# A change to a kernel

A Trainium2 kernel in Tile. Each change is traced through the code before it is run; then its result is given, and at the end why.

## The inputs

From the reference program:

~~~python
D_MODEL = 1024
BATCH = 1
SEQ = 1024
DEPTH = 2
N_A = DEPTH // 2
N_B = DEPTH - N_A
CHUNK = 128
D_GATE = D_MODEL
N_GROUPS = 8
GROUP_DIM = D_GATE // N_GROUPS
N_HEADS = 8
HEAD_DIM = 64
V_DIM = 2 * HEAD_DIM
QK_WIDTH = N_HEADS * 2 * HEAD_DIM
V_WIDTH = N_HEADS * V_DIM
Q_BLOCK = 128
D_FF = int(math.ceil(8 * D_MODEL / 3 / 256) * 256)
EPS = 1e-6
kernel_name = "yoco_gmlp_diffattn_alibi_swiglu"
_drawn_inputs = setup_inputs
def setup_inputs(seed: int = 0) -> dict:
    key = jax.random.key(seed)
    ks = jax.random.split(key, 20)
    f32 = jnp.float32
    def w(k, shape, fan_in):
        return jax.random.normal(k, shape, f32) * (fan_in ** -0.5)
    def gain(k, shape):
        return 1.0 + 0.05 * jax.random.normal(k, shape, f32)
    return {
        "x": jax.random.normal(ks[0], (BATCH, SEQ, D_MODEL), f32),
        "a_norm": gain(ks[1], (N_A, D_MODEL)),
        "a_w_in": w(ks[2], (N_A, D_MODEL, 2 * D_GATE), D_MODEL),
        "a_v_norm": gain(ks[3], (N_A, D_GATE)),
        "a_w_sp": w(ks[4], (N_A, N_GROUPS, CHUNK, CHUNK), CHUNK),
        "a_b_sp": 1.0 + 0.1 * jax.random.normal(ks[5], (N_A, N_GROUPS, CHUNK), f32),
        "a_w_out": w(ks[6], (N_A, D_GATE, D_MODEL), D_GATE),
        "ffn_norm": gain(ks[7], (DEPTH, D_MODEL)),
        "ffn_w_gu": w(ks[8], (DEPTH, D_MODEL, 2 * D_FF), D_MODEL),
        "ffn_w_down": w(ks[9], (DEPTH, D_FF, D_MODEL), D_FF),
        "kv_norm": gain(ks[10], (D_MODEL,)),
        "kv_w": w(ks[11], (D_MODEL, QK_WIDTH + V_WIDTH), D_MODEL),
        "b_norm": gain(ks[12], (N_B, D_MODEL)),
        "b_w_q": w(ks[13], (N_B, D_MODEL, QK_WIDTH), D_MODEL),
        "b_lambda": 0.1 * jax.random.normal(ks[14], (N_B, 4, HEAD_DIM), f32),
        "b_subln": gain(ks[15], (N_B, V_DIM)),
        "b_w_o": w(ks[16], (N_B, V_WIDTH, D_MODEL), V_WIDTH),
        "final_norm": gain(ks[17], (D_MODEL,)),
    }
def setup_inputs(seed=0):
    import zlib
    import numpy as np
    out = dict(_drawn_inputs(seed))
    spreads = {}
    factors = {'b_norm': 2.912}
    for name, (base, spread) in spreads.items():
        noise = np.random.default_rng([zlib.crc32(name.encode()), seed]).standard_normal(out[name].shape)
        drawn = base * np.exp(spread * noise) if base else spread * noise
        out[name] = __import__('jax').numpy.asarray(drawn.astype(out[name].dtype))
    for name, factor in factors.items():
        out[name] = (out[name] * factor).astype(out[name].dtype)
    return out
~~~

## The kernel

This version passes the check below. Parts that the changes do not touch are left out, as marked.

~~~python
import math
from contextlib import ExitStack
import concourse.bass as bass
import concourse.tile as tile
from concourse import mybir
from concourse.masks import make_identity
from concourse._compat import with_exitstack
F32 = mybir.dt.float32
F32R = mybir.dt.float32r
BF16 = mybir.dt.bfloat16
AF = mybir.ActivationFunctionType
ALU = mybir.AluOpType
PSUM = bass.MemoryType.PSUM
P = 128
D = 1024
S = 1024
KD = D // P
NT = S // P
FF = 2816
NF = FF // P
H = 8
EPS = 1e-6
BIG = 3.0e38
MANUAL = {mybir.EngineType.PE}
LAM_INIT = 0.8 - 0.6 * math.exp(-0.3 * 1)
@with_exitstack
def trunk(ctx, tc, out, x, a_norm, w_in, gv, w_spT, b_sp, w_out, ffn_norm, w_gu, w_down,
          kv_norm, w_k, w_v, b_norm, w_q, b_lambda, b_subln, w_o, final_norm):
    nc = tc.nc
    V, A, G, T = nc.vector, nc.scalar, nc.gpsimd, nc.tensor
    def pool(stack, name, bufs=1, **kw):
        return stack.enter_context(tc.tile_pool(name=name, bufs=bufs, reuse_waits="tile", **kw))
    def right(stack, name, bufs=1):
        return pool(stack, name, bufs, side="right")
    const = ctx.enter_context(tc.tile_pool(name="const", bufs=1))
    sm = pool(ctx, "small", 4)
    xs = pool(ctx, "xs", 8)
    ident = const.tile([P, P], F32, name="ident")
    make_identity(nc, ident)
    mhalf = const.tile([P, 1], F32, name="mhalf")
    V.memset(mhalf, -0.5)
    junk = const.tile([P, D], BF16, name="junk")
    def col(ap, n, name):
        t = const.tile([P, n], F32, name=name)
        G.dma_start(out=t, in_=ap)
        return t
    def bcast(p, ap, name, n=D, **kw):
        t = p.tile([P, n], F32, name=name, **kw)
        G.dma_start(out=t, in_=ap.partition_broadcast(P))
        return t
    def new_x(src=None):
        ts = []
        for t in range(NT):
            ts.append(xs.tile([P, D], F32, name="x", tag="xs"))
            if src is not None:
                nc.sync.dma_start(out=ts[t], in_=src[t])
        return ts
    def rstd_of(ss, scale, name):
        m = sm.tile([P, 1], F32, name=name + "_m", tag="s_m")
        V.tensor_scalar(m, ss, scale, EPS, ALU.mult, ALU.add)
        r = sm.tile([P, 1], F32, name=name + "_r", tag="s_r")
        G.tensor_tensor(r, m, mhalf, op=ALU.pow)
        return r
    def rms(xt, hn, gain):
        ss = sm.tile([P, 1], F32, name="ss", tag="s_ss")
        A.activation(junk, xt, AF.Square, accum_out=ss)
        r = rstd_of(ss, 1.0 / D, "rms")
        if gain is None:
            V.tensor_scalar(hn, xt, r, None, ALU.mult)
        else:
            V.scalar_tensor_tensor(hn, xt, r, gain, ALU.mult, ALU.mult)
    def split(hi, lo, src):
        A.copy(hi, src)
        V.tensor_tensor(lo, src, hi.bitcast(F32), op=ALU.subtract)
    def transpose4(trp, src):
        ps = trp.tile([P, 4, P], F32, name="tr")
        for k in range(4):
            T.transpose(ps[:, k], src[:, k * P:(k + 1) * P], ident)
        return ps
    def split_T(trp, src, hi, lo, t):
        c = slice((t % 4) * P, (t % 4) * P + P)
        for j in range(2):
            ps = transpose4(trp, src[:, j * 512:j * 512 + 512])
            split(hi[:, 4 * j:4 * j + 4, c], lo[:, 4 * j:4 * j + 4, c], ps)
    def new_hT(hp):
        hi, lo = [], []
        for h in range(2):
            hi.append(hp.tile([P, KD, 512], F32R, name="hT_hi", tag="hT"))
            lo.append(hp.tile([P, KD, 512], F32R, name="hT_lo", tag="hT"))
        return hi, lo
    class Pieces:
        def __init__(self, raw_pool, raw_tag, w_pools, pattern):
            self.raw, self.raw_tag, self.w, self.pattern, self.n = raw_pool, raw_tag, w_pools, pattern, 0
        def __call__(self, ap, gain=None):
            raw = self.raw.tile([P, 1024], F32, name="raw", tag=self.raw_tag)
            nc.sync.dma_start(out=raw, in_=ap)
            if gain is not None:
                v = raw.rearrange("p (k c) -> p k c", k=gain.shape[1])
                G.tensor_tensor(v, v, gain, op=ALU.mult)
            p = self.w[self.pattern[self.n % len(self.pattern)]]
            self.n += 1
            hi = p.tile([P, 1024], F32R, name="w_hi")
            lo = p.tile([P, 1024], F32R, name="w_lo")
            split(hi, lo, raw)
            return hi, lo
    def mm3(ps, terms):
        n = len(terms)
        for i, ((ah, al), (bh, bl)) in enumerate(terms):
            T.matmul(ps, ah, bh, start=(i == 0), stop=False)
            T.matmul(ps, ah, bl, start=False, stop=False)
            T.matmul(ps, al, bh, start=False, stop=(i == n - 1))
    def proj_rows(mmp, hT, get_piece, ncb, post):
        hi, lo = hT
        for cb in range(ncb):
            ws = [get_piece(cb, kp) for kp in range(4)]
            for t in range(NT):
                h, c = t // 4, slice((t % 4) * P, (t % 4) * P + P)
                ps = mmp.tile([P, 512], F32, name="mm")
                terms = []
                for k in range(KD):
                    wh, wl = ws[k // 2]
                    cs = slice((k % 2) * 512, (k % 2) * 512 + 512)
                    terms.append(((hi[h][:, k, c], lo[h][:, k, c]), (wh[:, cs], wl[:, cs])))
                mm3(ps, terms)
                post(cb, t, ps)
    x_v = x.rearrange("(t p) d -> t p d", p=P)
    out_v = out.rearrange("(t p) d -> t p d", p=P)
    xscr = [tc.dram_tile([NT, P, D], F32, name=f"xscr{i}") for i in range(4)]
    ascr = [tc.dram_tile([NF, P, S], F32, name=f"ascr{i}") for i in range(2)]
    vscr = tc.dram_tile([H, P, NT, 2 * P], F32R, name="vscr")
    oscr = tc.dram_tile([2, P, H, S], F32R, name="oscr")
    def ffn_up(xt, layer, ascr, xscr):
        with ExitStack() as st:
            b_t4 = pool(st, f"gT4{layer}")
            op = pool(st, f"gs{layer}", 2)
            sp = pool(st, f"gS{layer}")
            raw1 = pool(st, f"graw1{layer}")
            w1 = pool(st, f"gw1{layer}", 2)
            raw0 = pool(st, f"graw0{layer}")
            b_11 = pool(st, f"gB11{layer}")
            b_21 = pool(st, f"gB21{layer}")
            gp = pool(st, f"ggain{layer}")
            b_t3 = right(st, f"gT3{layer}")
            b_22 = right(st, f"gB22{layer}")
            b_t2 = right(st, f"gT2{layer}")
            b_t1 = right(st, f"gT1{layer}")
            mmp = pool(st, f"gmm{layer}", 2, space=PSUM)
            trp = pool(st, f"gtr{layer}", 2, space=PSUM)
            hi, lo = {}, {}
            for n, p in (("B11", b_11), ("B21", b_21), ("T1", b_t1), ("T2", b_t2), ("B22", b_22), ("T3", b_t3), ("T4", b_t4)):
                hi[n] = p.tile([P, 4, 512], F32R, name=n + "h")
                lo[n] = p.tile([P, 4, 512], F32R, name=n + "l")
            gb = bcast(gp, ffn_norm[layer], "gb")
            def put(n, t, src):
                c = slice((t % 4) * P, (t % 4) * P + P)
                split(hi[n][:, :, c], lo[n][:, :, c], transpose4(trp, src))
            left, rest = slice(0, 512), slice(512, 1024)
            for t in range(NT):
                nc.sync.dma_start(out=xscr[t], in_=xt[t])
                rms(xt[t], xt[t], gb)
                if t < 4:
                    put("B11", t, xt[t][:, left])
                    put("B21", t, xt[t][:, rest])
                else:
                    p = xt[t - 4]
                    V.tensor_tensor(p[:, left], xt[t][:, left], p[:, left], op=ALU.subtract)
                    put("T1", t, p[:, left])
                    V.tensor_tensor(p[:, left], xt[t][:, rest], p[:, left], op=ALU.subtract)
                    put("T2", t, p[:, left])
            n_w, n_raw = [0], [0]
            def weight(src):
                i = n_w[0]
                n_w[0] += 1
                if i < 8 or i % 7 < 2:
                    w = w1.tile([P, 2, 4, P], F32R, name="wg")
                else:
                    w = xs.tile([P, 2, 4, P], F32R, name="wg", tag="xs")
                split(w[:, 0], w[:, 1], src)
                return w
            def product(ps, w, b, start):
                for k in range(4):
                    T.matmul(ps, w[:, 0, k], hi[b][:, k], start=start and k == 0, stop=False, skip_group_check=not start)
                    T.matmul(ps, w[:, 0, k], lo[b][:, k], start=False, stop=False, skip_group_check=not start)
                    T.matmul(ps, w[:, 1, k], hi[b][:, k], start=False, stop=k == 3, skip_group_check=not start)
            def unit(j, gu, res):
                raw = (raw1 if n_raw[0] % 2 else raw0).tile([P, 2, 2, 4, P], F32, name="graw")
                n_raw[0] += 1
                nc.sync.dma_start(out=raw.rearrange("p a b k c -> p (a b k c)"), in_=w_gu[layer, j, gu])
                a11, a12, a21, a22 = raw[:, 0, 0], raw[:, 0, 1], raw[:, 1, 0], raw[:, 1, 1]
                s = {n: sp.tile([P, 4, P], F32, name=n) for n in ("S1", "S2", "S3", "S4")}
                G.tensor_tensor(s["S1"], a21, a22, op=ALU.add)
                G.tensor_tensor(s["S2"], s["S1"], a11, op=ALU.subtract)
                G.tensor_tensor(s["S4"], a12, s["S2"], op=ALU.subtract)
                G.tensor_tensor(s["S3"], a11, a21, op=ALU.subtract)
                X = mmp.tile([P, 512], F32, name="X")
                Y = mmp.tile([P, 512], F32, name="Y")
                Z = mmp.tile([P, 512], F32, name="Z")
                def snap(name, src):
                    r = op.tile([P, 512], F32, name=f"{name}{gu}", bufs=2 - gu)
                    A.copy(r, src)
                    return r
# ... lines 202 to 209 left out
                yield
                product(X, weight(s["S3"]), "T3", False)
                V.tensor_tensor(c22, c22, X, op=ALU.add)
                product(Z, weight(s["S4"]), "B22", False)
                V.tensor_tensor(c12, c12, Z, op=ALU.add)
                product(X, weight(a22), "T4", False)
                res += [c11, c12, X, c22]
            def gate(g):
                c11, c12, X, c22 = g
                c21 = op.tile([P, 512], F32, name="c210")
                for c in (c11, c22, c12):
                    A.activation(c, c, AF.Silu)
                A.activation(c21, X, AF.Silu)
                return c11, c12, c21, c22
            def finish(j, g, u):
                c11, c12, c21, c22 = g
                d11, d12, X, d22 = u
                for c, d, ch, h in ((c11, d11, j, 0), (c22, d22, j + NF // 2, 1), (c12, d12, j, 1), (c21, X, j + NF // 2, 0)):
                    V.tensor_tensor(c, c, d, op=ALU.mult)
                    nc.sync.dma_start(out=ascr[ch, :, h * 512:h * 512 + 512], in_=c)
            g, u = [], []
            first = [unit(0, 0, g), unit(0, 1, u)]
            for f in first:
                next(f)
            for t in range(4, NT):
                p = xt[t - 4]
                put("B22", t, xt[t][:, rest])
                G.tensor_tensor(xt[t][:, left], xt[t][:, rest], xt[t][:, left], op=ALU.subtract)
                put("T3", t, xt[t][:, left])
                G.tensor_tensor(p[:, rest], p[:, rest], p[:, left], op=ALU.subtract)
                put("T4", t, p[:, rest])
            for _ in first[0]:
                pass
            gg = gate(g)
            for _ in first[1]:
                pass
            finish(0, gg, u)
# ... lines 247 to 254 left out
    def ffn_down(layer, ascr, xscr, finish):
        with ExitStack() as st:
            d23 = right(st, f"d23{layer}", 2)
            cp = right(st, f"comb{layer}", 5)
            d01 = right(st, f"d01{layer}", 2)
            dz = right(st, f"dz{layer}", 1)
            psp = [pool(st, f"dps{i}{layer}", 1, space=PSUM) for i in range(2)]
            step_of = [0]
            half = NF // 2
            def load(js):
                rs = []
                for _ in js:
                    p = (d01, d01, d23, d23, dz)[step_of[0] % 5]
                    step_of[0] += 1
                    rs.append(p.tile([P, 10, 512], F32, name="draw"))
                for part in range(2):
                    for r, j in zip(rs, js):
                        c, b = j + part * half, 4 * part
                        nc.sync.dma_start(out=r[:, b:b + 4:2], in_=ascr[c].rearrange("p (h c) -> p h c", h=2))
                        nc.sync.dma_start(out=r[:, b + 1:b + 4:2], in_=w_down[layer, c].rearrange("p (h c) -> p h c", h=2))
                return rs
            def sums(r, which):
                A11, B11, A21, B12, A12, B21, A22, B22, S, T1 = (r[:, i] for i in range(10))
                if which == 0:
                    V.tensor_tensor(S, A21, A22, op=ALU.add)
                    V.tensor_tensor(T1, B12, B11, op=ALU.subtract)
                    G.tensor_tensor(A21, A11, A21, op=ALU.subtract)
                    G.tensor_tensor(B12, B22, B12, op=ALU.subtract)
                elif which == 1:
                    V.tensor_tensor(A11, S, A11, op=ALU.subtract)
                    V.tensor_tensor(B11, B22, T1, op=ALU.subtract)
                elif which == 2:
                    V.tensor_tensor(S, A12, A11, op=ALU.subtract)
                else:
                    G.tensor_tensor(B22, B21, B11, op=ALU.subtract)
            def product(ps, rs, pair, a_first, start, tile_outer=False):
                n = len(rs)
                ops = []
                for r in rs:
                    h = cp.tile([P, 2, 512], F32R, name="ch")
                    l = cp.tile([P, 2, 512], F32R, name="cl")
                    A.copy(h, r[:, pair:pair + 2])
                    V.tensor_tensor(l, r[:, pair:pair + 2], h.bitcast(F32), op=ALU.subtract)
                    ops.append((h, l))
                a, b = (0, 1) if a_first else (1, 0)
                order = [(i, m) for i in range(n) for m in range(4)]
                if tile_outer:
                    order = [(i, m) for m in range(4) for i in range(n)]
                for i, m in order:
# ... lines 304 to 307 left out
                    T.matmul(ps[m], l[:, a, c], h[:, b], start=False, stop=i == n - 1, skip_group_check=not start)
            def add(ps, half, cb):
                for m in range(4):
                    d = xt[half * 4 + m][:, cb * 512:cb * 512 + 512]
                    V.tensor_tensor(d, d, ps[m], op=ALU.add)
            four = lambda p: [p.tile([P, 512], F32, name=f"d{m}") for m in range(4)]
            xt = None
            j0 = 0
            for g, n in enumerate((2, 3, 3, 3)):
# ... lines 317 to 322 left out
                X = four(px)
                product(X, rs, 0, True, True)
                add(X, 0, 0)
                Z = four(pz)
# ... lines 327 to 340 left out
                Y = four(pz)
# ... lines 342 to 348 left out
                product(X, rs, 6, True, False, tile_outer=last)
                add(X, 1, 0)
                if last:
                    for t in range(4, 8):
                        finish(xt, t)
            return xt
    with ExitStack() as front:
        hp = right(front, "hT0", 4)
        mmp = pool(front, "mm0", 4, space=PSUM)
        trp = pool(front, "tr0", 2, space=PSUM)
        hT = new_hT(hp)
        uz = ([], [])
        with ExitStack() as st:
            gp = pool(st, "gmlp")
            tp = pool(st, "gtmp", 2)
            wp = [pool(st, "w0", 6)]
            rawp = pool(st, "raw0", 3)
            scp = pool(st, "sc0", 2, space=PSUM)
            piece = Pieces(rawp, "raw", wp, (0,))
            gb = bcast(gp, a_norm, "gb_a")
            for t in range(NT):
                xt = tp.tile([P, D], F32, name="x_in")
                nc.sync.dma_start(out=xt, in_=x_v[t])
                hn = tp.tile([P, D], F32, name="hn")
                rms(xt, hn, gb)
                split_T(trp, hn, hT[0][t // 4], hT[1][t // 4], t)
            gvb = bcast(gp, gv, "gvb")
            bsp = col(b_sp, H, "bsp")
            wsp_raw = rawp.tile([P, 1024], F32, name="raw")
            nc.sync.dma_start(out=wsp_raw, in_=w_spT)
            for g in range(H):
                gs = slice(g * P, g * P + P)
                G.affine_select(out=wsp_raw[:, gs], in_=wsp_raw[:, gs], pattern=[[1, P]],
                                compare_op=ALU.is_ge, fill=0.0, base=0, channel_multiplier=-1)
            sp_h = gp.tile([P, 1024], F32R, name="sp_h")
            sp_l = gp.tile([P, 1024], F32R, name="sp_l")
            split(sp_h, sp_l, wsp_raw)
            e = new_x()
            def spatial(h):
                for g in range(H):
                    gs = slice(g * P, g * P + P)
                    vh = tp.tile([P, 4, P], F32R, name="vh")
                    vl = tp.tile([P, 4, P], F32R, name="vl")
                    for j in range(4):
                        split(vh[:, j], vl[:, j], e[4 * h + j][:, gs])
                    ps = scp.tile([P, 512], F32, name="sc")
                    mm3(ps, [((sp_h[:, gs], sp_l[:, gs]),
                              (vh.rearrange("p j c -> p (j c)"), vl.rearrange("p j c -> p (j c)")))])
                    for j in range(4):
                        A.activation(e[4 * h + j][:, gs], ps[:, j * P:(j + 1) * P], AF.Identity, bias=bsp[:, g:g + 1])
            def post_in(cb, t, ps):
                cs = slice((cb % 2) * 512, (cb % 2) * 512 + 512)
                if cb < 2:
                    A.activation(e[t][:, cs], ps, AF.Gelu_apprx_tanh)
                    if cb == 1:
                        st6 = sm.tile([P, 2, 6], F32, name="st6")
                        for j in range(2):
                            V.bn_stats(st6[:, j], e[t][:, j * 512:(j + 1) * 512])
                        mv = sm.tile([P, 2], F32, name="mv")
                        V.bn_aggr(mv, st6)
                        r = rstd_of(mv[:, 1:2], 1.0, "ln")
                        V.tensor_scalar(e[t], e[t], mv[:, 0:1], r, ALU.subtract, ALU.mult)
                        G.tensor_tensor(e[t], e[t], gvb, op=ALU.mult)
                        if t % 4 == 3:
                            spatial(t // 4)
                else:
                    u = tp.tile([P, 512], F32, name="u")
                    A.activation(u, ps, AF.Gelu_apprx_tanh)
                    V.tensor_tensor(e[t][:, cs], e[t][:, cs], u, op=ALU.mult)
                    if cb == 3 and t % 4 == 3:
                        for n in range(2):
                            uz[n].append(hp.tile([P, KD, 512], F32R, name=f"uz{n}", tag="hT"))
                        for tt in range(t - 3, t + 1):
                            split_T(trp, e[tt], uz[0][tt // 4], uz[1][tt // 4], tt)
            in_order = (2, 3, 0, 1)
            proj_rows(mmp, hT, lambda cb, kp: piece(w_in[in_order[cb], kp]), 4, post_in)
        def add_to(xt):
            def post(cb, t, ps):
                cs = slice(cb * 512, cb * 512 + 512)
                V.tensor_tensor(xt[t][:, cs], xt[t][:, cs], ps, op=ALU.add)
            return post
        with ExitStack() as st:
            wp = [pool(st, "w1", 6)]
            piece = Pieces(pool(st, "raw1", 2), "raw", wp, (0,))
            xt = new_x(x_v)
            proj_rows(mmp, uz, lambda cb, kp: piece(w_out[cb, kp]), 2, add_to(xt))
    ffn_up(xt, 0, ascr[0], xscr[0])
    xt = ffn_down(0, ascr[0], xscr[0], lambda xt, t: None)
    with ExitStack() as mid:
        hp = right(mid, "hT1", 4)
        kvg = col(kv_norm, KD, "kvg")
        bg = col(b_norm, KD, "bg")
        with ExitStack() as att:
            mmp = pool(att, "mm1", 2, space=PSUM)
            trp = pool(att, "tr1", 2, space=PSUM)
            scp = pool(att, "sc1", 3, space=PSUM)
            po_p = pool(att, "po", 1, space=PSUM)
            xn = new_hT(hp)
            with ExitStack() as st:
                tp = pool(st, "kvtmp", 2)
                piece = Pieces(pool(st, "rawv", 3), "raw", [pool(st, "wv", 6)], (0,))
                for t in range(NT):
                    nc.sync.dma_start(out=xscr[1][t], in_=xt[t])
                    rms(xt[t], xt[t], None)
                    split_T(trp, xt[t], xn[0][t // 4], xn[1][t // 4], t)
                def post_v(cb, t, ps):
                    vt = tp.tile([P, 4, 2, P], F32R, name="vt")
                    split(vt[:, :, 0], vt[:, :, 1], ps.rearrange("p (h c) -> p h c", c=P))
                    for j in range(4):
                        G.dma_start(out=vscr[cb * 4 + j, :, t, :], in_=vt[:, j].rearrange("p a c -> p (a c)"))
                proj_rows(mmp, xn, lambda cb, kp: piece(w_v[cb, kp], kvg[:, 2 * kp:2 * kp + 2].unsqueeze(2).broadcast_to([P, 2, 512])),
                          2, post_v)
            wq_p = pool(att, "wqk", 3)
            kp_ = pool(att, "k", 2)
            qp = pool(att, "q", 2)
            ep = pool(att, "e", 2)
            atp = pool(att, "aT", 4)
            op = pool(att, "o", 2)
            piece = Pieces(xs, "xs", [wq_p], (0,))
            lam4 = ep.tile([P, 512], F32, name="E00", bufs=2)
            G.dma_start(out=lam4[:, :256], in_=b_lambda.partition_broadcast(P))
            ls = const.tile([P, 2], F32, name="ls")
            for j in range(2):
                V.tensor_tensor_reduce(out=lam4[:, 256:320], in0=lam4[:, j * 128:j * 128 + 64], in1=lam4[:, j * 128 + 64:j * 128 + 128],
                                       scale=1.0, scalar=0.0, op0=ALU.mult, op1=ALU.add, accum_out=ls[:, j:j + 1])
            le = const.tile([P, 2], F32, name="le")
            A.activation(le, ls, AF.Exp)
            nlam = const.tile([P, 1], F32, name="nlam")
            V.tensor_tensor(nlam, le[:, 1:2], le[:, 0:1], op=ALU.subtract)
            V.tensor_scalar(nlam, nlam, -LAM_INIT, None, ALU.add)
            sub = col(b_subln, 1, "sub")
            subg = const.tile([P, 1], F32, name="subg")
            V.tensor_scalar(subg, sub, 1.0 - LAM_INIT, None, ALU.mult)
            def proj_stream():
                for h in range(H):
                    K = [kp_.tile([P, S], F32R, name=f"K{m}") for m in range(2)]
                    Vt = kp_.tile([P, NT, 2 * P], F32R, name="Vt")
                    nc.gpsimd.dma_start(out=Vt, in_=vscr[h])
                    Q = []
                    heads.append((K, Vt, Q))
                    for part in range(4):
                        half = part % 2
                        hs = slice(half * 512, half * 512 + 512)
                        wh, wl = get_w(h, part // 2)
                        ps = mmp.tile([P, 512], F32, name="mm")
                        for k in range(KD):
                            ks = slice(k * P, (k + 1) * P)
                            T.matmul(ps, wh[:, ks], xn[0][half][:, k], start=(k == 0), stop=False)
                            T.matmul(ps, wh[:, ks], xn[1][half][:, k], start=False, stop=False)
                            T.matmul(ps, wl[:, ks], xn[0][half][:, k], start=False, stop=(k == KD - 1))
                            if k < KD - 1:
                                yield
                        q = [qp.tile([P, 2, 512], F32R, name=f"Q{m}") for m in range(2)] if part > 1 else None
                        for m in range(2):
                            own, oth = slice(m * 64, m * 64 + 64), slice(64 - m * 64, 128 - m * 64)
                            if part < 2:
                                A.copy(K[m][own, hs], ps[own])
                                V.tensor_tensor(K[m][oth, hs], ps[own], K[m][own, hs].bitcast(F32), op=ALU.subtract)
                            else:
                                A.activation(q[m][own, 0], ps[own], AF.Copy, scale=0.125)
                                V.scalar_tensor_tensor(q[m][own, 1], ps[own], 0.125, q[m][own, 0].bitcast(F32), ALU.mult, ALU.subtract)
                                nc.gpsimd.dma_start(out=q[m][oth], in_=q[m][own])
                        if part > 1:
                            Q.append(q)
                        yield
            heads, weights = [], {}
            def get_w(h, kind):
                if h < H and (h, kind) not in weights:
                    src, g = ((w_k, kvg), (w_q, bg))[kind]
                    weights[h, kind] = piece(src[h], g.unsqueeze(2).broadcast_to([P, KD, P]))
                return weights.get((h, kind))
            biases = []
            for h in range(H):
                biases.append(None)
            def bias_of(h):
                if biases[h] is None:
                    bias = xs.tile([P, S], F32, name="bias", tag="xs")
                    if h == 0:
                        G.iota(bias, pattern=[[1, S]], base=P - S, channel_multiplier=-1, allow_small_or_imprecise_dtypes=True)
                        G.affine_select(out=bias[:, S - P:], in_=bias[:, S - P:], pattern=[[-1, P]], compare_op=ALU.is_ge,
                                        fill=-BIG, base=0, channel_multiplier=1)
                        G.tensor_scalar(bias, bias, 0.5, None, ALU.mult)
                    else:
                        G.tensor_scalar(bias, biases[h - 1], 0.5, None, ALU.mult)
                    biases[h] = bias
                return biases[h]
            class Block:
                shared = {}
                def __init__(self, h, qb):
                    self.h, self.qb, self.half, self.qq = h, qb, qb // 4, qb % 4
                    self.L = (qb + 1) * P
                    self.E = [None, None]
                    if self.qq == 0:
                        Block.shared[h, self.half] = (op.tile([P, 4, P], F32, name="on"), sm.tile([P, 4], F32, name="s0"),
                                                      sm.tile([P, 4], F32, name="so"))
                    self.on4, self.s0, self.so = Block.shared[h, self.half]
                def scores(self, m):
                    K, _, Q = heads[self.h]
# ... lines 547 to 555 left out
                    if m == 0:
                        self.s1 = sm.tile([P, 1], F32, name="s1", tag="s_s1")
                    acc = self.s1 if m else self.s0[:, qq:qq + 1]
                    if self.half:
                        Em = xs.tile([P, S], F32, name="E", tag="xs")
                    else:
                        Em = ep.tile([P, 512], F32, name=f"E{m}0")
                    nm = None
                    for a, b in cuts:
                        n = max(b - a, 256)
                        ps = scp.tile([P, 512], F32, name="sc")
                        T.matmul(ps[:, :n], Q[self.half][m][:, 0, qs], K[m][:, a:a + n], start=True, stop=False)
                        T.matmul(ps[:, :n], Q[self.half][m][:, 1, qs], K[m][:, a:a + n], start=False, stop=True)
                        nm2 = sm.tile([P, 1], F32, name="nm", tag="s_nm")
# ... lines 570 to 575 left out
                def combine(self):
                    L, qq, E = self.L, self.qq, self.E
                    cc = sm.tile([P, 1], F32, name="cc", tag="s_cc")
                    V.reciprocal(self.s1, self.s1)
                    V.scalar_tensor_tensor(cc, self.s0[:, qq:qq + 1], nlam, self.s1, ALU.mult, ALU.mult)
                    V.scalar_tensor_tensor(E[0][:, :L], E[1][:, :L], cc, E[0][:, :L], ALU.mult, ALU.add)
                def transposes(self):
                    self.aT = []
                    nblk = self.qb + 1
                    for j in range(0, nblk, 4):
                        nb = min(4, nblk - j)
                        ps = trp.tile([P, 512], F32, name="tr")
                        for k in range(nb):
                            T.transpose(ps[:, k * P:(k + 1) * P], self.E[0][:, (j + k) * P:(j + k + 1) * P], ident)
                        ah = atp.tile([P, 512], F32R, name="aT_hi")
                        al = atp.tile([P, 512], F32R, name="aT_lo")
# ... lines 592 to 595 left out
                def values(self):
                    Vt = heads[self.h][1]
                    po = po_p.tile([P, 512], F32, name="po")
# ... lines 599 to 607 left out
                    oj = op.tile([P, P], F32, name="oj", bufs=1)
                    A.activation(oj, on, AF.Square, accum_out=self.so[:, self.qq:self.qq + 1])
                def norm(self):
                    on4, s0, so = self.on4, self.s0, self.so
                    e2 = sm.tile([P, 4], F32, name="e2")
                    V.scalar_tensor_tensor(e2, s0, EPS, s0, ALU.mult, ALU.mult)
                    V.scalar_tensor_tensor(e2, so, 1.0 / P, e2, ALU.mult, ALU.add)
                    r = sm.tile([P, 4], F32, name="r4")
                    G.tensor_tensor(r, e2, mhalf.broadcast_to([P, 4]), op=ALU.pow)
                    for qq in range(4):
                        A.activation(on4[:, qq], on4[:, qq], AF.Copy, scale=r[:, qq:qq + 1])
                def output(self, direct=None):
                    oT = trp.tile([P, 512], F32, name="tr")
                    for qq in range(4):
                        T.transpose(oT[:, qq * P:(qq + 1) * P], self.on4[:, qq], ident)
                    hs = slice(self.half * 512, self.half * 512 + 512)
                    if self.h == H - 1:
                        oh, ol = o_b[0][:, 3, hs], o_b[1][:, 3, hs]
                    else:
                        oh = op.tile([P, 512], F32R, name="oh", bufs=1)
                        ol = op.tile([P, 512], F32R, name="ol", bufs=1)
                    A.activation(oh, oT, AF.Copy, scale=subg)
                    V.scalar_tensor_tensor(ol, oT, subg, oh.bitcast(F32), ALU.mult, ALU.subtract)
                    if self.h < H - 1:
                        G.dma_start(out=oscr[0, :, self.h, hs], in_=oh)
                        G.dma_start(out=oscr[1, :, self.h, hs], in_=ol)
            o_a, o_b = [], []
            def out_terms(o, ws, t):
                c = slice(t * P, t * P + P)
                r = []
                for hh in range(4):
                    wh, wl = ws[hh // 2]
                    cs = slice((hh % 2) * 512, (hh % 2) * 512 + 512)
                    r.append(((o[0][:, hh, c], o[1][:, hh, c]), (wh[:, cs], wl[:, cs])))
                return r
            def out_stream():
                xa = [kp_.tile([P, 2, 512], F32, name=f"xa{m}", tag=f"K{m}") for m in range(2)]
                n = 0
                for cb in range(2):
                    cs = slice(cb * 512, cb * 512 + 512)
                    for t in range(NT):
# ... lines 649 to 651 left out
                        ps = mmp.tile([P, 512], F32, name="mm")
                        for i, ((ah, al), (bh, bl)) in enumerate(out_terms(o_a, wo_a[cb], t)):
# ... lines 654 to 656 left out
                            if i < 3:
                                yield
                        V.tensor_tensor(xb, xb, ps, op=ALU.add)
                        nc.sync.dma_start(out=xscr[2][t, :, cs], in_=xb)
                        yield
            wo_a = [[], []]
            stream = proj_stream()
            tail = out_stream()
            def fill(n, h):
                for _ in range(n):
                    next(tail if h == H - 1 else stream, None)
            per_slot = (2, 3, 3, 4, 4, 5, 6, 5)
            tail_slot = (6, 6, 7, 8, 8, 9, 10, 10)
            with tc.manual_schedule(engines=MANUAL):
                get_w(0, 0), get_w(0, 1)
                get_w(1, 0)
                fill(36, 0)
                blocks = [(h, qb) for h in range(H) for qb in range(NT)]
                cur = Block(*blocks[0])
                cur.scores(0)
                cur.scores(1)
                cur.combine()
                todo = []
                prev = None
                for i, (h, qb) in enumerate(blocks):
                    if (h, qb) == (H - 1, 0):
                        for n in range(2):
                            o_a.append(hp.tile([P, 4, S], F32R, name=f"oa{n}", tag="hT"))
                            G.dma_start(out=o_a[n], in_=oscr[n, :, 0:4])
                        for n in range(2):
                            o_b.append(hp.tile([P, 4, S], F32R, name=f"ob{n}", tag="hT"))
                        wo_a[0] = [piece(w_o[0, kp]) for kp in range(2)]
                    if (h, qb) == (H - 1, 3):
                        for n in range(2):
                            G.dma_start(out=o_b[n][:, 0:3], in_=oscr[n, :, 4:7])
                        wo_a[1] = [piece(w_o[1, kp]) for kp in range(2)]
                    n = (tail_slot if h == H - 1 else per_slot)[qb]
                    nxt = Block(*blocks[i + 1]) if i + 1 < len(blocks) else None
                    if nxt:
                        nxt.scores(0)
                    fill(n // 2, h)
                    if prev:
                        prev.values()
                        if prev.qq == 3:
                            prev.norm()
                            todo.append((i + 2, prev))
                    if nxt:
                        nxt.scores(1)
# ... lines 705 to 714 left out
                    prev, cur = cur, nxt
                prev.values()
                prev.norm()
                for _, b in todo:
                    b.output()
                prev.output()
        with ExitStack() as st:
            mmp = pool(st, "mm2", 4, space=PSUM)
            piece = Pieces(pool(st, "raw2", 2), "raw", [pool(st, "w2", 6)], (0,))
            xt = new_x(xscr[2])
            for cb in range(2):
                cs = slice(cb * 512, cb * 512 + 512)
                ws = [piece(w_o[cb, kp]) for kp in (2, 3)]
                for t in range(NT):
                    ps = mmp.tile([P, 512], F32, name="mm")
                    mm3(ps, out_terms(o_b, ws, t))
                    V.tensor_tensor(xt[t][:, cs], xt[t][:, cs], ps, op=ALU.add)
    ffn_up(xt, 1, ascr[1], xscr[3])
    fin = pool(ctx, "fin", 2)
    fg = bcast(fin, final_norm, "fg", bufs=1)
    def finish(xt, t):
        y = fin.tile([P, D], F32, name="y")
        rms(xt[t], y, fg)
        nc.sync.dma_start(out=out_v[t], in_=y)
    ffn_down(1, ascr[1], xscr[3], finish)
def _layout(i):
    import numpy as np
    def rows(w):
        n = w.shape[1] // 512
        return w.reshape(4, 2, P, n, 512).transpose(3, 0, 2, 1, 4).reshape(n, 4, P, 1024)
    def cols(w):
        n = w.shape[1] // P
        return w.reshape(KD, P, n, P).transpose(2, 1, 0, 3).reshape(n, P, 1024)
# ... lines 748 to 761 left out
def kernel(**inputs):
    import concourse.bacc as bacc
    from concourse.bass_utils import run_bass_kernel_spmd
    arrays = _layout(inputs)
    nc = bacc.Bacc("TRN2", target_bir_lowering=False, num_devices=1)
    aps = {n: nc.dram_tensor("in_" + n, a.shape, mybir.dt.from_np(a.dtype), kind="ExternalInput").ap()
           for n, a in arrays.items()}
    out = nc.dram_tensor("out_y", (S, D), F32, kind="ExternalOutput").ap()
    with tile.TileContext(nc, schedule_with_timeline_sim=True) as tc:
        trunk(tc, out, **aps)
    r = run_bass_kernel_spmd(nc, [{"in_" + n: a for n, a in arrays.items()}], core_ids=[0])
    return r.results[0]["out_y"].reshape(1, S, D)
~~~

## The check

Each version is built for the chip and then run in the instruction-level simulator with its race detector on. The run must end, and the outputs must be finite and agree with the reference within bounds. A version can fail by a data race, a semaphore race, a deadlock, NaN or inf, wrong values, a read of memory that it has not written, or a refusal by the build. The simulator fills memory that was never written with NaN and refuses most reads of bytes that still belong to an earlier tile. Tile gives a tile its slot at its first write; tiles of one tag take their slots in the order in which the code first writes them, while other ready work may be reordered; a deadlock over slots is found when the kernel is built.

## Change 1, to the kernel above

~~~diff
--- before.py
+++ after.py
@@ -21,6 +21,7 @@
 H = 8
 EPS = 1e-6
 BIG = 3.0e38
+AHEAD = 700
 MANUAL = {mybir.EngineType.PE}
 LAM_INIT = 0.8 - 0.6 * math.exp(-0.3 * 1)
 @with_exitstack
@@ -42,11 +43,11 @@
     junk = const.tile([P, D], BF16, name="junk")
     def col(ap, n, name):
         t = const.tile([P, n], F32, name=name)
-        G.dma_start(out=t, in_=ap)
+        nc.sync.dma_start(out=t, in_=ap)
         return t
     def bcast(p, ap, name, n=D, **kw):
         t = p.tile([P, n], F32, name=name, **kw)
-        G.dma_start(out=t, in_=ap.partition_broadcast(P))
+        nc.sync.dma_start(out=t, in_=ap.partition_broadcast(P))
         return t
     def new_x(src=None):
         ts = []
@@ -82,9 +83,10 @@
         for j in range(2):
             ps = transpose4(trp, src[:, j * 512:j * 512 + 512])
             split(hi[:, 4 * j:4 * j + 4, c], lo[:, 4 * j:4 * j + 4, c], ps)
-    def new_hT(hp):
+    def new_hT(*pools):
         hi, lo = [], []
         for h in range(2):
+            hp = pools[h % len(pools)]
             hi.append(hp.tile([P, KD, 512], F32R, name="hT_hi", tag="hT"))
             lo.append(hp.tile([P, KD, 512], F32R, name="hT_lo", tag="hT"))
         return hi, lo
@@ -131,15 +133,15 @@
     oscr = tc.dram_tile([2, P, H, S], F32R, name="oscr")
     def ffn_up(xt, layer, ascr, xscr):
         with ExitStack() as st:
+            w1 = pool(st, f"gw1{layer}", 2)
+            gp = pool(st, f"ggain{layer}")
             b_t4 = pool(st, f"gT4{layer}")
             op = pool(st, f"gs{layer}", 2)
             sp = pool(st, f"gS{layer}")
             raw1 = pool(st, f"graw1{layer}")
-            w1 = pool(st, f"gw1{layer}", 2)
             raw0 = pool(st, f"graw0{layer}")
             b_11 = pool(st, f"gB11{layer}")
             b_21 = pool(st, f"gB21{layer}")
-            gp = pool(st, f"ggain{layer}")
             b_t3 = right(st, f"gT3{layer}")
             b_22 = right(st, f"gB22{layer}")
             b_t2 = right(st, f"gT2{layer}")
@@ -155,18 +157,19 @@
                 c = slice((t % 4) * P, (t % 4) * P + P)
                 split(hi[n][:, :, c], lo[n][:, :, c], transpose4(trp, src))
             left, rest = slice(0, 512), slice(512, 1024)
-            for t in range(NT):
-                nc.sync.dma_start(out=xscr[t], in_=xt[t])
-                rms(xt[t], xt[t], gb)
-                if t < 4:
-                    put("B11", t, xt[t][:, left])
-                    put("B21", t, xt[t][:, rest])
-                else:
-                    p = xt[t - 4]
-                    V.tensor_tensor(p[:, left], xt[t][:, left], p[:, left], op=ALU.subtract)
-                    put("T1", t, p[:, left])
-                    V.tensor_tensor(p[:, left], xt[t][:, rest], p[:, left], op=ALU.subtract)
-                    put("T2", t, p[:, left])
+            with tc.high_priority(offset=AHEAD):
+                for t in range(NT):
+                    nc.sync.dma_start(out=xscr[t], in_=xt[t])
+                    rms(xt[t], xt[t], gb)
+                    if t < 4:
+                        put("B11", t, xt[t][:, left])
+                        put("B21", t, xt[t][:, rest])
+                    else:
+                        p = xt[t - 4]
+                        V.tensor_tensor(p[:, left], xt[t][:, left], p[:, left], op=ALU.subtract)
+                        put("T1", t, p[:, left])
+                        V.tensor_tensor(p[:, left], xt[t][:, rest], p[:, left], op=ALU.subtract)
+                        put("T2", t, p[:, left])
             n_w, n_raw = [0], [0]
             def weight(src):
                 i = n_w[0]
@@ -233,11 +236,12 @@
                 next(f)
             for t in range(4, NT):
                 p = xt[t - 4]
+                G.tensor_tensor(xt[t][:, left], xt[t][:, rest], xt[t][:, left], op=ALU.subtract)
+                G.tensor_tensor(p[:, rest], p[:, rest], p[:, left], op=ALU.subtract)
+            for t in range(4, NT):
+                put("T3", t, xt[t][:, left])
                 put("B22", t, xt[t][:, rest])
-                G.tensor_tensor(xt[t][:, left], xt[t][:, rest], xt[t][:, left], op=ALU.subtract)
-                put("T3", t, xt[t][:, left])
-                G.tensor_tensor(p[:, rest], p[:, rest], p[:, left], op=ALU.subtract)
-                put("T4", t, p[:, rest])
+                put("T4", t, xt[t - 4][:, rest])
             for _ in first[0]:
                 pass
             gg = gate(g)
@@ -264,7 +268,7 @@
             def load(js):
                 rs = []
                 for _ in js:
-                    p = (d01, d01, d23, d23, dz)[step_of[0] % 5]
+                    p = (d01, d01, d23, d23, dz, d01, d01, dz, d23, d23, d01)[step_of[0]]
                     step_of[0] += 1
                     rs.append(p.tile([P, 10, 512], F32, name="draw"))
                 for part in range(2):
@@ -276,7 +280,7 @@
             def sums(r, which):
                 A11, B11, A21, B12, A12, B21, A22, B22, S, T1 = (r[:, i] for i in range(10))
                 if which == 0:
-                    V.tensor_tensor(S, A21, A22, op=ALU.add)
+                    G.tensor_tensor(S, A21, A22, op=ALU.add)
                     V.tensor_tensor(T1, B12, B11, op=ALU.subtract)
                     G.tensor_tensor(A21, A11, A21, op=ALU.subtract)
                     G.tensor_tensor(B12, B22, B12, op=ALU.subtract)
@@ -367,7 +371,7 @@
             piece = Pieces(rawp, "raw", wp, (0,))
             gb = bcast(gp, a_norm, "gb_a")
             for t in range(NT):
-                xt = tp.tile([P, D], F32, name="x_in")
+                xt = xs.tile([P, D], F32, name="x_in", tag="xs")
                 nc.sync.dma_start(out=xt, in_=x_v[t])
                 hn = tp.tile([P, D], F32, name="hn")
                 rms(xt, hn, gb)
@@ -428,14 +432,15 @@
                 V.tensor_tensor(xt[t][:, cs], xt[t][:, cs], ps, op=ALU.add)
             return post
         with ExitStack() as st:
-            wp = [pool(st, "w1", 6)]
-            piece = Pieces(pool(st, "raw1", 2), "raw", wp, (0,))
+            wp = [pool(st, "wa", 2), pool(st, "wb", 4)]
+            piece = Pieces(pool(st, "raw1", 2), "raw", wp, (0, 0, 1, 1, 1, 1, 1, 1))
             xt = new_x(x_v)
             proj_rows(mmp, uz, lambda cb, kp: piece(w_out[cb, kp]), 2, add_to(xt))
     ffn_up(xt, 0, ascr[0], xscr[0])
     xt = ffn_down(0, ascr[0], xscr[0], lambda xt, t: None)
     with ExitStack() as mid:
-        hp = right(mid, "hT1", 4)
+        hp = (pool(mid, "hTa", 2), right(mid, "hTb", 2))
+        wq_p = pool(mid, "wqk", 3)
         kvg = col(kv_norm, KD, "kvg")
         bg = col(b_norm, KD, "bg")
         with ExitStack() as att:
@@ -443,7 +448,7 @@
             trp = pool(att, "tr1", 2, space=PSUM)
             scp = pool(att, "sc1", 3, space=PSUM)
             po_p = pool(att, "po", 1, space=PSUM)
-            xn = new_hT(hp)
+            xn = new_hT(*hp)
             with ExitStack() as st:
                 tp = pool(st, "kvtmp", 2)
                 piece = Pieces(pool(st, "rawv", 3), "raw", [pool(st, "wv", 6)], (0,))
@@ -458,7 +463,6 @@
                         G.dma_start(out=vscr[cb * 4 + j, :, t, :], in_=vt[:, j].rearrange("p a c -> p (a c)"))
                 proj_rows(mmp, xn, lambda cb, kp: piece(w_v[cb, kp], kvg[:, 2 * kp:2 * kp + 2].unsqueeze(2).broadcast_to([P, 2, 512])),
                           2, post_v)
-            wq_p = pool(att, "wqk", 3)
             kp_ = pool(att, "k", 2)
             qp = pool(att, "q", 2)
             ep = pool(att, "e", 2)
@@ -507,7 +511,11 @@
                             else:
                                 A.activation(q[m][own, 0], ps[own], AF.Copy, scale=0.125)
                                 V.scalar_tensor_tensor(q[m][own, 1], ps[own], 0.125, q[m][own, 0].bitcast(F32), ALU.mult, ALU.subtract)
-                                nc.gpsimd.dma_start(out=q[m][oth], in_=q[m][own])
+                                if h < H - 1:
+                                    G.dma_start(out=q[m][oth], in_=q[m][own])
+                                else:
+                                    A.activation(q[m][oth, 0], ps[own], AF.Copy, scale=0.125)
+                                    V.scalar_tensor_tensor(q[m][oth, 1], ps[own], 0.125, q[m][own, 0].bitcast(F32), ALU.mult, ALU.subtract)
                         if part > 1:
                             Q.append(q)
                         yield
@@ -681,10 +689,11 @@
                 for i, (h, qb) in enumerate(blocks):
                     if (h, qb) == (H - 1, 0):
                         for n in range(2):
-                            o_a.append(hp.tile([P, 4, S], F32R, name=f"oa{n}", tag="hT"))
-                            G.dma_start(out=o_a[n], in_=oscr[n, :, 0:4])
+                            o_a.append(hp[0].tile([P, 4, S], F32R, name=f"oa{n}", tag="hT"))
+                        for n in range(8):
+                            G.dma_start(out=o_a[n % 2][:, n // 2], in_=oscr[n % 2, :, n // 2])
                         for n in range(2):
-                            o_b.append(hp.tile([P, 4, S], F32R, name=f"ob{n}", tag="hT"))
+                            o_b.append(hp[1].tile([P, 4, S], F32R, name=f"ob{n}", tag="hT"))
                         wo_a[0] = [piece(w_o[0, kp]) for kp in range(2)]
                     if (h, qb) == (H - 1, 3):
                         for n in range(2):
@@ -718,10 +727,11 @@
                 for _, b in todo:
                     b.output()
                 prev.output()
-        with ExitStack() as st:
-            mmp = pool(st, "mm2", 4, space=PSUM)
-            piece = Pieces(pool(st, "raw2", 2), "raw", [pool(st, "w2", 6)], (0,))
-            xt = new_x(xscr[2])
+            xt = new_x()
+            for cb in range(2):
+                cs = slice(cb * 512, cb * 512 + 512)
+                for t in range(NT):
+                    nc.sync.dma_start(out=xt[t][:, cs], in_=xscr[2][t, :, cs])
             for cb in range(2):
                 cs = slice(cb * 512, cb * 512 + 512)
                 ws = [piece(w_o[cb, kp]) for kp in (2, 3)]
~~~

### Trace

1. The hunks in order:
 - `AHEAD = 700`, a constant.
 - `col` and `bcast` issue from `nc.sync` instead of `G`.
 - `new_hT(*pools)` picks a pool per half.
 - `ffn_up`: `w1` and `gp` open first; the row loop goes under `tc.high_priority(offset=AHEAD)`; the eight `G` subtractions move ahead of the T3/B22/T4 puts.
 - `ffn_down`: an 11-entry pool table replaces `% 5`; `S` is summed on `G`.
 - Front: `x_in` takes tag `xs` of pool `xs`; the output projection's weights split into `wa` (2) and `wb` (4).
 - `mid`: `hp` becomes two pools of 2; `wq_p` opens in `mid`.
 - Head 7: the Q copy to the other partitions becomes `A` plus `V` work.
 - `o_a` comes from `hp[0]` with eight DMAs, `o_b` from `hp[1]`.
 - Tail: the `with` that opened `mm2`, `raw2` and `w2` goes; `xt = new_x()` is filled by half-row DMAs, and the last projection runs inside `att`.

2. `bcast` and `col` on sync: plain copies, no cast and no accumulate, F32 destinations. The Trainium skill's DMA page ties only cast and accumulate to GpSimd, so the issuing engine is legal. The source step-0 broadcast is a read, which may repeat.

3. `new_hT(*hp)`: h=0 puts hi and lo in `hTa`, h=1 puts hi and lo in `hTb`. Each tile is 8*512*4 = 16 KiB, two per pool, bufs 2. The front call `new_hT(hp)` gives `pools` of length 1, so `h % 1 = 0` and all four tiles land in the old pool. Both calls fit.

4. `ffn_up` reorder: does a put read changed bytes? For t=4, p=xt[0], `G` writes `xt[4][:, left] = rest - left`, then `p[:, rest] -= p[:, left]`. After that `put("T3", 4, xt[4][:, left])`, `put("B22", 4, xt[4][:, rest])` and `put("T4", 4, xt[0][:, rest])`. `xt[4][:, rest]` is written by neither subtraction, and t=5..7 touch xt[5..7] and xt[1..3] only. Values are as before. The priority block keeps its statements' data dependences, which Tile tracks; its offset rule is not printed.

5. `ffn_down` table: group sizes 2+3+3+3 = 11 match eleven entries, and `step_of` is fresh per call. Slots: group 0 d01,d01; group 1 d23,d23,dz; group 2 d01,d01,dz; group 3 d23,d23,d01. The dz of group 2 waits on group 1's dz, and the last d01 waits on a d01 of group 2; each waits on an earlier group. The lines that call `load` are partly left out; the waits printed point backwards. `S` on `G` reads and writes SBUF only.

6. `x_in` on tag `xs`: eight tiles, each last read by `rms`. `e = new_x()` then reuses those slots, and nothing that `rms` needs depends on `e`. No circle.

7. `wa`/`wb`: pieces 0,1 go to `wa`, 2,3 and 4..7 to `wb`. Pieces 6,7 are the fifth and sixth in `wb` and wait for pieces 2,3, read in cb=0's matmuls, which precede cb=1's. Closed.

8. Space in `mid` during the V projection: hT 64, wq 3*8 = 24, xs 32, kvtmp 8, rawv 12, wv 48, together 188 KiB plus small constants, against about 208 usable in the SBUF page. The attention part has the same pools as before. The exact margin for the tiny tiles cannot be formed, but growth there is nil.

9. Head 7's Q: the old DMA copied both planes of `q[m][own]` to `oth`. The new lines write `oth,0` as 0.125*ps[own] and `oth,1` as 0.125*ps[own] minus `q[m][own, 0]`. Same content; each `V` instruction has one PSUM tensor input and one SBUF input. The shifted output is the form `K[m][oth, hs]` has.

10. `o_a`: do eight DMAs cover the tile? n=0..7 gives plane n%2 and head n//2 = 0,0,1,1,2,2,3,3. All four heads of both planes are written. Its slots are `xn` half 0's; the projection stream has 8*4*8 = 256 yields, and 36 + 7*32 = 260 steps are taken before head 7's slots, so every reader of `xn` is already written in the code. Closed.

11. Tail: which `piece` does the last loop call? The removed lines held `piece = Pieces(pool(st, "raw2", 2), ...)`. The last remaining assignment before it is `piece = Pieces(xs, "xs", [wq_p], (0,))`. Hence `piece(w_o[0, 2])` runs `raw = self.raw.tile([P, 1024], F32, name="raw", tag=self.raw_tag)` in pool `xs`, tag `xs`, whose depth is `xs = pool(ctx, "xs", 8)`.

12. Slots of tag `xs` by hand at the tail. `xt = new_x()` names eight tiles, `tag="xs"`. First writes come in code order: cb=0, t=0 writes xt[0], ..., t=7 writes xt[7]; these take slots as the E, bias and raw tiles of attention release them. When xt[7] is placed, all eight slots hold xt[0..7]. The cb=1 DMAs write the same tiles.

13. Next first write on that tag: the raw of `piece(w_o[0, 2])`, the ninth. It needs one of xt[0..7] released, and a release depends on every accessor. Accessors still to come: `V.tensor_tensor(xt[t][:, cs], xt[t][:, cs], ps, op=ALU.add)` for cb=0 and cb=1, then `ffn_up(xt, 1, ...)`, which stores and normalises xt. The add reads `ps`, which reads `ws`, which is split from that raw. So raw waits for xt[0] (or any other), and each xt waits for raw: a circle.

14. Can reordering break it? Raw could be placed before xt[7] only if first writes of one tag left code order, which they do not. Could an xt tile be finished sooner? Every t has an add in cb=0, and every add needs all of `ws`, including pieces 2 and 3, so none can. Do the left-out lines rebind `piece`? Those between the printed parts of `att` are unchanged and in the passing code served this same name for `wo_a`; a rebinding is not visible, and the printed binding is `xs`. Correction to step 6's comfort: there the later tiles did not feed the earlier ones; here they do.

15. PSUM at the tail: `mmp` is now `mm1`, two banks, with 2+2+3+1 = 8 in total; fits. The `wq_p` slots, 3 deep, hold `wo_a[1]` and rotate as `out_stream` finishes; no fault is visible.

16. Weighing: every other place closes on printed lines. The ninth `xs` tile, waiting on eight live ones whose completion needs it, stands on every schedule and should be found while the build allocates slots, before any simulation. The forecast is a deadlock over slots.

Verdict before the run: it deadlocks (chance of passing: 4 in 100).

### Result

The version deadlocked.

~~~text
DeadlockException: Deadlock detected!
Tile raw_13003 (needed by I-13004, InstDMACopy from kernel.py::98) is waiting for a slot of tag 'xs' of pool 'xs' (bufs=8); all of that tag's slots are held by x_12979, x_12980, x_12981, x_12982, x_12983, x_12984, x_12985, x_12986.
Tile graw_13867 (needed by I-13868, InstDMACopy from kernel.py::191) is waiting for a slot of tag 'graw' (without tag= or offset=, a tile's tag is its name) of pool 'graw01' (bufs=1); all of that tag's slots are held by graw_13508.
Tile graw_13999 (needed by I-14000, InstDMACopy from kernel.py::191) is waiting for a slot of tag 'graw' (without tag= or offset=, a tile's tag is its name) of pool 'graw11' (bufs=1); all of that tag's slots are held by graw_13588.
If the tiles on a line above must be live at the same time, raise bufs= for their tag or give some of them another tag.
  line 780, in kernel: with tile.TileContext(nc, schedule_with_timeline_sim=True) as tc:
~~~

## Trying a fix

Steps 11 to 14 found it: raw_13003 is the ninth tile, x_12979 to x_12986 the eight holders of tag xs, bufs=8. The graw lines, from layer 1's ffn_up, follow. The tail's raws need slots outside xs; tag Q0 of qp offers two of equal size.

~~~diff
--- before.py
+++ after.py
@@ -728,4 +728,5 @@
                     b.output()
                 prev.output()
+            piece = Pieces(qp, "Q0", [wq_p], (0,))
             xt = new_x()
             for cb in range(2):
~~~

Each raw is 4 KiB, like a Q0 tile, and no pool grows. The two slots come free after head 7's scores, which need no xt. Weights still rotate through three wq_p slots: the fourth tail piece waits for the cb=0 matmuls, whose adds need xt, now free of any raw. The risk is a fault behind the deadlock, in the new Q lines or the priority block, since the simulator has not run. Chance of passing: 83 in 100.

The patched version passed the check.

The run confirms that raw tiles outside tag `xs` end the deadlock and that nothing hidden behind it fails the check; the patched version was not run on a chip. The patch cures the fault and keeps every hunk. The last projection's raw loads now wait for head 7's readers to release `Q0`. The priority block and the head 7 Q lines passed together with the rest, not alone.

## Why change 1 failed

A tile's slot returns only after its last accessor, so a tile must not wait on a tag whose slots are all held by tiles that need that tile's own result. Here each x tile's adds need `ps`, which needs `ws`, split from the raw. Before the change the deleted `with` gave the last projection's `piece` its own pool `raw2`, outside `xs`, and so kept the two apart.

On a chip. The build stops while the instructions are being ordered, so no program exists and nothing reaches a chip.

The trace in hindsight. The forecast holds, by the right cause; steps 11 to 13 decided it. Recounted: 11 load entries, 256 yields against 36 + 224 = 260 steps, 188 KiB, 8 PSUM banks. Step 16's "every other place closes on printed lines" overstates: step 5 leans on left-out calls of `load`, as it says, and step 10's 260 counts a second fill per slot where only `fill(n // 2, h)` is printed. Neither touches the verdict. Step 14 left open whether left-out lines rebind `piece`; the message's tag `xs` settles that, at the failing call, none had moved it off `xs`. The message names no `draw` tile, and the patched version passes with step 5's table unchanged. No second fault showed.

To carry over. When a change removes a scope that rebinds a helper, find the binding the later calls now use, and count its tag's slots against the tiles held live until those calls' results are consumed.
